# A change to a kernel

A Trainium2 kernel in Tile. Each change is traced through the code before it is run; then its result is given, and at the end why.

## The inputs

From the reference program:

~~~python
D_MODEL = 1024
BATCH = 1
SEQ = 256
DEPTH = 2
HEAD_DIM = 64
MOBA_HEADS = 4
DIFF_HEADS = 4
DSA_HEADS = 4
DIFF_V_DIM = 2 * HEAD_DIM
IDX_HEADS = 8
IDX_DIM = 64
MOBA_BLOCK = 256
MOBA_TOPK = 3
DSA_TOPK_MAX = 256
ROPE_THETA = 10000.0
EPS = 1e-6
Q_BLOCK = 128
MOBA_Q_CHUNK = 32
D_FF = -(-8 * D_MODEL // (3 * 256)) * 256
MOBA_W = MOBA_HEADS * HEAD_DIM
DIFF_QK_W = DIFF_HEADS * 2 * HEAD_DIM
DIFF_V_W = DIFF_HEADS * DIFF_V_DIM
DSA_W = DSA_HEADS * HEAD_DIM
IDX_Q_W = IDX_HEADS * IDX_DIM
MIX_W = MOBA_W + DIFF_V_W + DSA_W
IN_COLS = 3 * MOBA_W + 2 * DIFF_QK_W + DIFF_V_W + 3 * DSA_W + IDX_Q_W + IDX_DIM + IDX_HEADS
kernel_name = "hybrid_moba_diff_dsa_block"
_drawn_inputs = setup_inputs
def setup_inputs(seed: int = 0) -> dict:
    key = jax.random.key(seed)
    ks = jax.random.split(key, 12)
    f32 = jnp.float32
    def nrm(k, shape, scale):
        return jax.random.normal(k, shape, f32) * scale
    return {
        "x": nrm(ks[0], (BATCH, SEQ, D_MODEL), 1.0),
        "attn_norm_g": 1.0 + nrm(ks[1], (DEPTH, D_MODEL), 0.05),
        "w_in": nrm(ks[2], (DEPTH, D_MODEL, IN_COLS), D_MODEL ** -0.5),
        "q_norm_g": 1.0 + nrm(ks[3], (DEPTH, 3, HEAD_DIM), 0.05),
        "k_norm_g": 1.0 + nrm(ks[4], (DEPTH, 3, HEAD_DIM), 0.05),
        "diff_lambda": nrm(ks[5], (DEPTH, 4, HEAD_DIM), 0.1),
        "diff_subln_g": 1.0 + nrm(ks[6], (DEPTH, DIFF_V_DIM), 0.05),
        "w_out": nrm(ks[7], (DEPTH, MIX_W, D_MODEL), MIX_W ** -0.5),
        "ffn_norm_g": 1.0 + nrm(ks[8], (DEPTH, D_MODEL), 0.05),
        "w_gate": nrm(ks[9], (DEPTH, D_MODEL, D_FF), D_MODEL ** -0.5),
        "w_up": nrm(ks[10], (DEPTH, D_MODEL, D_FF), D_MODEL ** -0.5),
        "w_down": nrm(ks[11], (DEPTH, D_FF, D_MODEL), D_FF ** -0.5),
    }
def setup_inputs(seed=0):
    import zlib
    import numpy as np
    out = dict(_drawn_inputs(seed))
    spreads = {}
    factors = {}
    for name, (base, spread) in spreads.items():
        noise = np.random.default_rng([zlib.crc32(name.encode()), seed]).standard_normal(out[name].shape)
        drawn = base * np.exp(spread * noise) if base else spread * noise
        out[name] = __import__('jax').numpy.asarray(drawn.astype(out[name].dtype))
    for name, factor in factors.items():
        out[name] = (out[name] * factor).astype(out[name].dtype)
    return out
~~~

## The kernel

This version passes the check below. Parts that the changes do not touch are left out, as marked.

~~~python
import math
from contextlib import ExitStack
import concourse.bass as bass
import concourse.tile as tile
from concourse import mybir
from concourse.masks import make_identity
from concourse._compat import with_exitstack
F32 = mybir.dt.float32
F32R = mybir.dt.float32r
AF = mybir.ActivationFunctionType
OP = mybir.AluOpType
AX = mybir.AxisListType
P = 128
D = 1024
KT = D // P
S = 256
NT = S // P
HD = 64
DFF = 2816
FC = 256
NFC = DFF // FC
EPS = 1e-6
NEG = -1.0e30
NEG_IDX = -3.0e38
TOPK = S // 4
CHUNKS = {
# ... lines 27 to 35 left out
PIECE = 1024
X_FIRST = {0: [(0, 0), (1, 0)], 1: [(0, 1), (1, 1)]}
OUT_ORDER = [(0, 1), (6, 7), (2, 3), (4, 5)]
LOG=[];NAMES=[]
class Slots:
    def __init__(self, tiles):
        self.free = [(0.0, n, t) for n, t in enumerate(tiles)]
        self.index = {id(t): n for n, t in enumerate(tiles)}
    def put(self, tile_, when):
        self.free.append((when, self.index[id(tile_)], tile_))
class Event:
    def __init__(self, count=1):
        self.count, self.time = count, 0.0
    def done(self, when):
        self.count -= 1
        self.time = max(self.time, when)
class Timeline:
    LATENCY = 200.0
    SPARE = 1500.0
    SAME = {"PE": 0.0, "DMA": 0.0, "ACT": 130.0, "DVE": 120.0, "POOL": 95.0}
    def __init__(self):
        self.clock = {e: 0.0 for e in self.SAME}
        self.threads = []
        self.seq = 0
    def spawn(self, gen, rank, when=0.0):
        self.seq += 1
        th = {"gen": gen, "rank": rank, "seq": self.seq, "t": when, "eng": None, "req": None}
        self._advance(th, None)
    def _advance(self, th, value):
        try:
            th["req"] = th["gen"].send(value)
        except StopIteration:
            if th in self.threads:
                self.threads.remove(th)
            return
        if th not in self.threads:
            self.threads.append(th)
    def _rank(self, th):
        r = th["rank"]
        return (r() if callable(r) else r, th["seq"])
    def run(self):
        while self.threads:
            best = None
            for th in self.threads:
                kind, arg = th["req"]
                if kind == "wait":
                    if arg.count > 0:
                        continue
                    cand = (max(th["t"], arg.time), 0, self._rank(th), None)
                elif kind == "get":
                    if not arg.free:
                        continue
                    cand = (max(th["t"], min(arg.free)[0]), 0, self._rank(th), None)
                else:
                    opts = []
                    for eng, ns, emit in arg:
                        lat = self.SAME[eng] if eng == th["eng"] else self.LATENCY
                        start = max(self.clock[eng], th["t"] + (lat if th["eng"] else 0.0))
                        opts.append((start + ns, start, eng, ns, emit))
                    end, start, eng, ns, emit = min(
                        opts, key=lambda o: o[0] + (self.SPARE if o[2] == "DVE" else 0.0)
                    )
                    cand = (start, 1, self._rank(th), (end, eng, emit))
                if best is None or cand[:3] < best[0][:3]:
                    best = (cand, th)
            assert best is not None, "threads wait on each other"
            (start, is_op, _, act_), th = best
            if is_op:
                end, eng, emit = act_
                LOG.append((eng,self.clock[eng],end-[o for o in th["req"][1] if o[0]==eng][0][1],end,th["gen"].__name__,getattr(th["gen"].gi_yieldfrom,"__name__",""),len(NAMES)))
                emit()
                LOG[-1]+=(len(NAMES),)
                self.clock[eng] = end
                th["t"], th["eng"] = end, eng
                self._advance(th, end)
            else:
                kind, arg = th["req"]
                if kind == "wait":
                    if arg.time > th["t"]:
                        th["eng"] = "any"
                    th["t"] = max(th["t"], arg.time)
                    self._advance(th, None)
                else:
                    got = min(arg.free)
                    arg.free.remove(got)
                    if got[0] > th["t"]:
                        th["eng"] = "any"
                    th["t"] = max(th["t"], got[0])
                    self._advance(th, got[2])
@with_exitstack
def hybrid_block(
# ... lines 127 to 132 left out
    k_norm_g: bass.AP,
    diff_lambda: bass.AP,
    diff_subln_g: bass.AP,
    w_out: bass.AP,
    ffn_norm_g: bass.AP,
    w_gate: bass.AP,
    w_up: bass.AP,
# ... lines 140 to 143 left out
):
    nc = tc.nc
    class Wrap:
        def __init__(self,e): self.e=e
        def __getattr__(self,k):
            f=getattr(self.e,k)
            def g(*a,**kw):
                r=f(*a,**kw); NAMES.append(r.ins.name if hasattr(r,'ins') else getattr(r,'name',None)); return r
            return g if callable(f) else f
    class WN:
        def __getattr__(self,k):
            v=getattr(tc.nc,k)
            return Wrap(v) if k in('tensor','vector','scalar','gpsimd','sync') else v
    nc0=nc
    nc = WN()
    depth = w_in.shape[0]
    x_in = x_in[0]
    out = out[0]
    sb = ctx.enter_context(tc.tile_pool(name="sb", bufs=1))
    ps = ctx.enter_context(tc.tile_pool(name="ps", bufs=1, space=bass.MemoryType.PSUM))
    ctx.enter_context(tc.manual_schedule())
    uid = [0]
    def tile_(shape, dtype=F32, tag="t", own=True):
        uid[0] += 1
        name = f"{tag}_{uid[0]}"
        return sb.tile(shape, dtype, tag=name if own else tag, name=name)
    banks = []
    for n in range(8):
        banks.append(ps.tile([P, 512], F32, tag=f"bank{n}", name=f"bank{n}"))
    def slots(n, shape, tag):
        return Slots([tile_(shape, tag=tag) for _ in range(n)])
    def A(n, emit, sbuf=False, ap=0):
        return ("op", [("ACT", n / 1.2 + (94 if sbuf else 51) + 93 * ap, emit)])
    def V(n, emit, fast=False, ap=0):
        return ("op", [("DVE", n / (1.92 if fast else 0.96) + 66 + 61 * ap, emit)])
    def G(ns, emit):
        return ("op", [("POOL", ns, emit)])
    def T(ns, emit):
        return ("op", [("PE", ns, emit)])
    def copy_op(dst, src, n, sbuf=False, scale=None):
        ap = 0 if scale is None else 1
        def on_act():
            if scale is None:
                nc.scalar.activation(dst, src, AF.Copy)
            else:
                nc.scalar.activation(dst, src, AF.Copy, scale=scale)
        def on_dve():
            if scale is None:
                nc.vector.tensor_copy(dst, src)
            else:
                nc.vector.tensor_scalar_mul(dst, src, scale)
        a = A(n, on_act, sbuf, ap)[1]
        d = V(n, on_dve, sbuf, ap)[1]
        return ("op", a + d)
    tl = Timeline()
    BANK = Slots(banks)
    xt = [tile_([P, D], tag="x") for t in range(NT)]
    x_ready = [[Event(), Event()] for t in range(NT)]
    ident = tile_([P, P], tag="ident")
    make_identity(nc0, ident)
    ngr = 2 * depth * KT + depth
    grows = tile_([ngr, P], tag="grows")
    gcol = tile_([P, ngr], tag="gcol")
    ropes = tile_([P, NT, 2, HD], tag="ropes")
    gqk = tile_([P, 2, depth * 3 * HD], tag="gqk")
    pens = tile_([P, 2, S], tag="pens")
    nhalf = tile_([P, 8], tag="nhalf")
    nc.gpsimd.memset(nhalf, -0.5)
    warm = tile_([P, 1], tag="warm")
    nlam = tile_([P, depth], tag="nlam")
    lsum = tile_([P, 2 * depth], tag="lsum")
    RAW = slots(3, [P, 2048], "raw")
    HL = Slots([tuple(tile_([P, 2048], F32R, tag=f"w{e}") for e in "hl") for _ in range(4)])
    W2 = slots(4, [P, 512], "w2")
    QR = slots(3, [P, 8, HD], "qr")
    SM = slots(2, [P, 3 * P], "sm")
    PP = slots(5, [P, 3 * P], "p")
    ATT = Slots(["a", "b", "c"])
    PT = slots(8, [P, 3 * P], "pT")
    SMALL = slots(24, [P, 8], "small")
    hT = tuple(tile_([P, KT, S], F32R, tag=f"h{e}") for e in "HL")
    mT = tuple(tile_([P, KT, S], F32R, tag=f"m{e}") for e in "HL")
    mH, mL = mT
    rc = tile_([P, NT, 6, HD], tag="rc")
    rs = tile_([P, NT, 6, HD], tag="rs")
    iqT = tile_([P, 4, S], tag="iqT")
    ikT = tile_([P, 1, S], tag="ikT")
    sqT, skT = tile_([P, 2, S], tag="sqT"), tile_([P, 2, S], tag="skT")
    mqT, mkT = sqT, skT
    sv, mv = [[tile_([P, 256], tag="v") for t in range(NT)] for _ in range(2)]
    dv = [tile_([P, 512], tag="dv") for t in range(NT)]
    sco = [tile_([P, S], tag="sco") for t in range(NT)]
    iws = [tile_([P, 8], tag="iw") for t in range(NT)]
    rx = [tile_([P, 1], tag="rx") for t in range(NT)]
    ss2 = [tile_([P, 2], tag="ss2") for t in range(NT)]
    rq = {k: [tile_([P, 8], tag="rq") for t in range(NT)] for k in "dsm"}
    se4 = {k: [tile_([P, 4], tag="se") for t in range(NT)] for k in "sm"}
    def heads(ap):
        return ap.rearrange("p (h d) -> p h d", d=HD)
    def kspan(t):
        return P * (t + 1)
    def toks(t):
        return slice(t * P, (t + 1) * P)
    def causal_pen(t):
        return pens[:, 0, S - kspan(t) :]
    def bcast(ap, n):
        return ap.unsqueeze(2).to_broadcast([P, ap.shape[1], n])
    def quarters(b):
        return b.rearrange("p (k q) -> p k q", q=P)
    def load_cols(src, kts, c0, c1):
        w = c1 - c0
        n = len(kts) * w
        def dma(raw):
            nc.sync.dma_start(
                raw[:, :n].rearrange("p (k c) -> p k c", c=w),
                src[kts[0] * P : (kts[-1] + 1) * P, c0:c1].rearrange("(k p) c -> p k c", p=P),
            )
        return n, w, dma
    def load_gu(l, fc, kts):
        n = len(kts) * 2 * FC
        def dma(raw):
            rv = raw[:, :n].rearrange("p (k s c) -> p k s c", s=2, c=FC)
            for s, w in enumerate((w_gate, w_up)):
                nc.sync.dma_start(
                    rv[:, :, s, :],
                    w[l, kts[0] * P : (kts[-1] + 1) * P, fc * FC : (fc + 1) * FC].rearrange(
                        "(k p) c -> p k c", p=P
                    ),
                )
        return n, 2 * FC, dma
    lo4, hi4 = [0, 1, 2, 3], [4, 5, 6, 7]
    def chunk_units(l, name):
        if l == 0 and name == "idx":
            return [[0, 1], [2, 3], hi4]
        if CHUNKS[name][1] - CHUNKS[name][0] <= 256:
            return [lo4 + hi4]
        return [lo4, hi4]
    plan = []
    for l in range(depth):
        for name in CHUNKS:
            c0, c1 = CHUNKS[name]
            for kts in chunk_units(l, name):
                plan.append(((l, name, kts[0]), load_cols(w_in[l], kts, c0, c1)))
        for kts in OUT_ORDER:
            plan.append(((l, "out", kts[0]), load_cols(w_out[l], kts, 0, D)))
# ... lines 289 to 296 left out
    units = {
        key: {"n": n, "w": w, "dma": dma, "raw": Event(), "ready": Event(),
              "h": [Event() for _ in range(0, n, PIECE)]}
        for key, (n, w, dma) in plan
    }
    ahead = [0]
    def load_thread():
        for n, u in enumerate(units.values()):
            if n in X_FIRST:
                for t, hf in X_FIRST[n]:
                    cs = slice(512 * hf, 512 * hf + 512)
                    e = yield (
                        "op",
                        [("DMA", 750.0, lambda: nc.sync.dma_start(xt[t][:, cs], x_in[toks(t), cs]))],
                    )
                    x_ready[t][hf].done(e + 2000.0)
            raw = yield ("get", RAW)
            u["tile"] = raw
            t = yield ("op", [("DMA", u["n"] * 512 / 350.0, lambda: u["dma"](raw))])
            u["raw"].done(t + 2000.0)
    def pieces(n):
        return [slice(c, min(c + PIECE, n)) for c in range(0, n, PIECE)]
    def high_thread():
        for u in units.values():
            yield ("wait", u["raw"])
            u["hl"] = yield ("get", HL)
            for n, cs in enumerate(pieces(u["n"])):
                t = yield copy_op(u["hl"][0][:, cs], u["tile"][:, cs], cs.stop - cs.start, True)
                u["h"][n].done(t)
    def low_thread():
        for u in units.values():
            for n, cs in enumerate(pieces(u["n"])):
                yield ("wait", u["h"][n])
                (h, lo), raw = u["hl"], u["tile"]
                t = yield V(
                    cs.stop - cs.start,
                    lambda: nc.vector.tensor_sub(lo[:, cs], raw[:, cs], h[:, cs].bitcast(F32)),
                )
            RAW.put(raw, t)
            ahead[0] += 1
            u["ready"].done(t)
    def split_rank():
        return 5 if ahead[0] < 2 else 60
    def weight(*key):
        u = units[key]
        yield ("wait", u["ready"])
        n, w = u["n"], u["w"]
        return [v[:, :n].rearrange("p (k c) -> p k c", c=w) for v in u["hl"]]
    def drop(t, *key):
        ahead[0] -= 1
        HL.put(units[key]["hl"], t)
    def mm3(o, aT, kt, tok, w, k, cols, start, stop):
        aH, aL = aT
        wH, wL = w
        n = cols.stop - cols.start
        def emit():
            nc.tensor.matmul(o, aH[:, kt, tok], wH[:, k, cols], start=start, stop=False)
            nc.tensor.matmul(o, aH[:, kt, tok], wL[:, k, cols], start=False, stop=False)
            nc.tensor.matmul(o, aL[:, kt, tok], wH[:, k, cols], start=False, stop=stop)
        return T(3 * (max(n, 256) / 2.4 + 3), emit)
    def rsqrt_mean(dst, ssum, n, inv):
        yield G(170, lambda: nc.gpsimd.tensor_scalar(dst, ssum, inv, EPS, op0=OP.mult, op1=OP.add))
        return (
            yield G(
                290 + 166 * n, lambda: nc.gpsimd.tensor_tensor(dst, dst, nhalf[:, :n], op=OP.pow)
            )
        )
    def transposes(pairs):
        def emit():
            for o, i in pairs:
                nc.tensor.transpose(o, i, ident)
        return T(109 * len(pairs), emit)
    def norm_thread(t, hf, g0, ready):
        yield ("wait", x_ready[t][hf])
        bank = yield ("get", BANK)
        b = quarters(bank)
        yield transposes(
            [(b[:, j, :], xt[t][:, (4 * hf + j) * P : (4 * hf + j + 1) * P]) for j in range(4)]
        )
        xg = yield ("get", W2)
        xv = quarters(xg)
        g = gcol[:, g0 + 4 * hf : g0 + 4 * hf + 4]
        e = yield V(512, lambda: nc.vector.tensor_mul(xv, b, bcast(g, P)), ap=1)
        BANK.put(bank, e)
        ks = slice(4 * hf, 4 * hf + 4)
        h, lo = hT[0][:, ks, toks(t)], hT[1][:, ks, toks(t)]
        yield copy_op(h, xv, 512, True)
        e = yield V(512, lambda: nc.vector.tensor_sub(lo, xv, h.bitcast(F32)))
        W2.put(xg, e)
        ready.done(e)
    def square_thread(t, hf, both):
        yield ("wait", x_ready[t][hf])
        junk = yield ("get", W2)
        e = yield A(
            512,
            lambda: nc.scalar.activation(
                junk, xt[t][:, 512 * hf : 512 * hf + 512], AF.Square,
                accum_out=ss2[t][:, hf : hf + 1],
            ),
            True, 1,
        )
        W2.put(junk, e)
        both.done(e)
    def rx_thread(t, both, ready):
        yield ("wait", both)
        s = ss2[t]
        yield G(170, lambda: nc.gpsimd.tensor_add(s[:, 0:1], s[:, 0:1], s[:, 1:2]))
        e = yield from rsqrt_mean(rx[t], s[:, 0:1], 1, 1.0 / D)
        ready.done(e)
    def norm(g0):
        h_ready = [[Event(), Event()] for t in range(NT)]
        r_ready = [Event() for t in range(NT)]
        for t in range(NT):
            both = Event(2)
            for hf in range(2):
                tl.spawn(norm_thread(t, hf, g0, h_ready[t][hf]), 0)
                tl.spawn(square_thread(t, hf, both), 1)
            tl.spawn(rx_thread(t, both, r_ready[t]), 1)
        return h_ready, r_ready
    def residual_thread(t, hf, bank, done, ready, last):
        cs = slice(512 * hf, 512 * hf + 512)
        yield ("wait", done)
        e = yield V(512, lambda: nc.vector.tensor_add(xt[t][:, cs], xt[t][:, cs], bank))
        BANK.put(bank, e)
        ready.done(e)
        if last:
            yield ("op", [("DMA", 800.0, lambda: nc.sync.dma_start(out[toks(t), cs], xt[t][:, cs]))])
    def rope_apply(b, nh, t, cv, sv_, dst):
        w2 = yield ("get", W2)
        bb = heads(w2)
        n = nh * HD
        yield V(
            n,
            lambda: nc.vector.scalar_tensor_tensor(
                dst, b, rx[t], cv.unsqueeze(1).to_broadcast([P, nh, HD]), op0=OP.mult, op1=OP.mult
            ),
            ap=1,
        )
        def cross(a, o):
            return lambda: nc.vector.scalar_tensor_tensor(
                bb[:, :nh, a : a + 32], b[:, :, o : o + 32], rx[t],
                sv_[:, a : a + 32].unsqueeze(1).to_broadcast([P, nh, 32]),
                op0=OP.mult, op1=OP.mult,
            )
        yield V(n // 2, cross(0, 32), ap=1)
        read = yield V(n // 2, cross(32, 0), ap=1)
        e = yield V(n, lambda: nc.vector.tensor_add(dst, dst, bb[:, :nh, :]))
        W2.put(w2, e)
        return read
    def head_rstd(b, n, t, dst, done):
        w2 = yield ("get", W2)
        sq = heads(w2)[:, :n, :]
        small = yield ("get", SMALL)
        if tl.clock["ACT"] + 2000.0 < tl.clock["DVE"]:
            for h in range(n):
                e = yield A(
                    HD,
                    lambda: nc.scalar.activation(
                        sq[:, h, :], b[:, h, :], AF.Square, scale=rx[t], accum_out=small[:, h : h + 1]
# ... lines 456 to 459 left out
        else:
            e = yield A(
                n * HD, lambda: nc.scalar.activation(sq, b, AF.Square, scale=rx[t]), ap=1
            )
            done["read"].done(e)
            e = yield V(
                n * HD,
                lambda: nc.vector.tensor_reduce(small[:, :n], sq, axis=AX.X, op=OP.add),
            )
        W2.put(w2, e)
        e = yield from rsqrt_mean(dst, small[:, :n], n, 1.0 / HD)
        SMALL.put(small, e)
        if done["neg"]:
            nq = done["neg"]
            e = yield G(
                170,
                lambda: nc.gpsimd.tensor_scalar_mul(dst[:, :nq], dst[:, :nq], -(HD ** -0.5)),
            )
        done["rstd"].done(e)
    def to_pairs(src, dsts, t, done):
        bank = yield ("get", BANK)
        b = quarters(bank)
        n = src.shape[1] // 2
        yield transposes([(b[:, j, :], src[:, 2 * j : 2 * j + 2, :]) for j in range(n)])
        at = 0
        for dst in dsts:
            m = dst.shape[1]
            e = yield copy_op(dst[:, :, toks(t)], b[:, at : at + m, :], m * P)
            at += m
        BANK.put(bank, e)
        done.done(e)
    def qk_thread(t, bank, full, r_ready, parts, rstd, done, r_done):
# ... lines 492 to 494 left out
        nq = sum(p[1] for p in parts if not p[3])
        ev = {"read": Event(), "rstd": Event(), "neg": nq}
        tl.spawn(head_rstd(b, 8, t, rstd, ev), 10, max(full.time, r_ready.time))
        q = yield ("get", QR)
        for h0, nh, j, _, _ in parts:
# ... lines 500 to 502 left out
        yield ("wait", ev["read"])
        BANK.put(bank, max(read, ev["read"].time))
        for h0, nh, _, key, _ in parts:
            if key:
                yield ("wait", ev["rstd"])
                ks = slice(h0, h0 + nh)
                yield V(
                    nh * HD,
                    lambda: nc.vector.tensor_mul(q[:, ks], q[:, ks], bcast(rstd[:, ks], HD)),
                )
        own = Event()
        yield from to_pairs(q, [p[4] for p in parts], t, own)
        QR.put(q, own.time)
        done.done(own.time)
        yield ("wait", ev["rstd"])
        r_done.done(ev["rstd"].time)
    def idx_thread(t, bank, full, r_ready, done):
        yield ("wait", full)
# ... lines 521 to 529 left out
        read = yield from rope_apply(
            heads(bank[:, 0:448]), 7, t, ropes[:, t, 0], ropes[:, t, 1], q[:, 0:7, :]
        )
        BANK.put(bank, read)
        yield V(64, lambda: nc.vector.tensor_copy(q[:, 7, :], q[:, 6, :]), fast=True)
        own = Event()
        yield from to_pairs(q, [iqT[:, 1:4, :], ikT], t, own)
        QR.put(q, own.time)
        done.done(own.time)
    def sv_iq_thread(t, bank, full, r_ready, done, v_done):
        yield ("wait", full)
        yield ("wait", r_ready)
        q = yield ("get", QR)
        read = yield from rope_apply(
            heads(bank[:, 256:384]), 2, t, ropes[:, t, 0], ropes[:, t, 1], q[:, 0:2, :]
        )
        e = yield copy_op(sv[t], bank[:, 0:256], 256, scale=rx[t])
        BANK.put(bank, max(e, read))
        v_done.done(e)
        own = Event()
        yield from to_pairs(q[:, 0:2, :], [iqT[:, 0:1, :]], t, own)
        QR.put(q, own.time)
        done.done(own.time)
    def v_thread(t, bank, full, r_ready, dst, n, done):
        yield ("wait", full)
        yield ("wait", r_ready)
        e = yield copy_op(dst, bank[:, :n], n, scale=rx[t])
        BANK.put(bank, e)
        done.done(e)
    def indexer(t, ready, scored, done, rank):
# ... lines 560 to 564 left out
        for g in range(4 // per):
            for e in range(2):
                hs = [e + 2 * (g * per + i) for i in range(per)]
                rows = slice(HD * e, HD * e + HD)
                token = yield ("get", ATT)
                bank = yield ("get", BANK)
                def scores():
                    for i, h in enumerate(hs):
                        nc.tensor.matmul(
                            bank[:, i * n : (i + 1) * n], iqT[rows, h // 2, toks(t)],
                            ikT[rows, 0, :n], start=True, stop=True,
                        )
                end = yield T(per * (n * 1.69 + 2), scores)
                scored.done(end)
                rl = yield ("get", W2)
                end = yield A(
                    512, lambda: nc.scalar.activation(rl, bank, AF.Relu, scale=HD ** -0.5)
                )
                BANK.put(bank, end)
                ATT.put(token, end)
                for i, h in enumerate(hs):
                    prev = pens[:, 1, S - n :] if first else sc
                    first = False
                    end = yield V(
                        n,
                        lambda: nc.vector.scalar_tensor_tensor(
# ... lines 591 to 598 left out
        for _ in range(TOPK // 8):
# ... lines 600 to 607 left out
        end = yield V(n, lambda: nc.vector.tensor_add(sc, sc, causal_pen(t)))
        done.done(end)
    def softmax_exp(bank, token, pen_of, nrq, se):
        sm = yield ("get", SM)
# ... lines 612 to 637 left out
    def score_op(qT, kT, pair, e, bank):
        rows = slice(HD * e, HD * e + HD)
        def emit():
            for t in range(NT):
                n = kspan(t)
                nc.tensor.matmul(
                    bank[:, t * P : t * P + n], qT[rows, pair, toks(t)], kT[rows, pair, :n],
                    start=True, stop=True,
                )
        return T(216 + 432, emit)
    def probs_T(p, pT):
        bank = yield ("get", BANK)
        e = yield transposes([(bank[:, n * P : (n + 1) * P], p[:, n * P : (n + 1) * P]) for n in range(3)])
        PP.put(p, e)
        e = yield copy_op(pT, bank[:, : 3 * P], 3 * P)
        BANK.put(bank, e)
        return e
# ... lines 655 to 659 left out
        bank = yield ("get", BANK)
# ... lines 661 to 669 left out
    def pv_ops(o, pT, v, cols, t):
        nc.tensor.matmul(o, pT[:, toks(t)], v[0][:, cols], start=True, stop=t == 0)
        if t == 1:
            nc.tensor.matmul(o, pT[:, 2 * P : 3 * P], v[1][:, cols], start=False, stop=True)
    def plain_out(t, pTs, se, v, kt0, ready, used, done):
        for ev in ready:
            yield ("wait", ev)
        bank = yield ("get", BANK)
        def emit():
            for h in range(4):
                cols = slice(h * HD, (h + 1) * HD)
                pv_ops(bank[:, cols], pTs[h], v, cols, t)
        e = yield T(4 * (t + 1) * 215, emit)
        used.done(e)
        if used.count == 0:
            for pT in pTs.values():
                PT.put(pT, used.time)
        on = yield ("get", QR)
        yield V(4, lambda: nc.vector.reciprocal(se[t], se[t]))
        e = yield V(
            256,
            lambda: nc.vector.tensor_mul(on[:, 0:4], heads(bank[:, :256]), bcast(se[t], HD)),
            ap=1,
        )
# ... lines 694 to 741 left out
    def diff_out(l, t, aTs, ready, used, done):
        for ev in ready:
            yield ("wait", ev)
        bank = yield ("get", BANK)
        b = quarters(bank)
        def emit():
            for h in range(4):
                pv_ops(b[:, h, :], aTs[h], dv, slice(h * P, (h + 1) * P), t)
        e = yield T(4 * (t + 1) * 218, emit)
        used.done(e)
        if used.count == 0:
            for aT in aTs.values():
                PT.put(aT, used.time)
        w2 = yield ("get", W2)
        sq = quarters(w2)
        ro = yield ("get", SMALL)
        for h in range(4):
# ... lines 759 to 764 left out
            )
        W2.put(w2, e)
        yield from rsqrt_mean(ro[:, :4], ro[:, :4], 4, 1.0 / P)
        on = yield ("get", QR)
# ... lines 769 to 774 left out
        e = yield transposes([(b2[:, h, :], onv[:, h, :]) for h in range(4)])
        QR.put(on, e)
        subg = gcol[:, 2 * depth * KT + l : 2 * depth * KT + l + 1]
        h, lo = mH[:, 2:6, toks(t)], mL[:, 2:6, toks(t)]
        yield copy_op(h, b2, 512, scale=subg)
        e = yield V(
            512,
            lambda: nc.vector.scalar_tensor_tensor(
                lo, b2, subg, h.bitcast(F32), op0=OP.mult, op1=OP.subtract
            ),
            ap=1,
        )
        BANK.put(bank2, e)
        done.done(e)
    def glu_thread(t, bank, full, r_ready, f4, done):
        yield ("wait", full)
        yield ("wait", r_ready)
        smt = yield ("get", SM)
        sg = smt[:, 0:FC]
        yield A(
            FC, lambda: nc.scalar.activation(sg, bank[:, 0:FC], AF.Silu, scale=rx[t]), ap=1
        )
        ppt = yield ("get", PP)
        ff = ppt[:, 0:FC]
        e = yield V(
            FC,
            lambda: nc.vector.scalar_tensor_tensor(
                ff, bank[:, FC : 2 * FC], rx[t], sg, op0=OP.mult, op1=OP.mult
            ),
            ap=1,
        )
        SM.put(smt, e)
        BANK.put(bank, e)
        bank2 = yield ("get", BANK)
        b2 = quarters(bank2)
        e = yield transposes([(b2[:, k, :], ff[:, k * P : (k + 1) * P]) for k in range(2)])
        PP.put(ppt, e)
        h, lo = f4[:, 0:2, toks(t)], f4[:, 2:4, toks(t)]
        yield copy_op(h, b2[:, 0:2, :], 256)
        e = yield V(256, lambda: nc.vector.tensor_sub(lo, b2[:, 0:2, :], h.bitcast(F32)))
        BANK.put(bank2, e)
        done.done(e)
    def start_thread(loaded):
        n = depth * KT
        nc.scalar.dma_start(grows[0:n, :], attn_norm_g.rearrange("l (k p) -> (l k) p", p=P))
        nc.scalar.dma_start(grows[n : 2 * n, :], ffn_norm_g.rearrange("l (k p) -> (l k) p", p=P))
        nc.scalar.dma_start(grows[2 * n :, :], diff_subln_g)
        nc.scalar.activation(warm, nhalf[:, 0:1], AF.Exp)
        yield ("wait", x_ready[NT - 1][0])
        nc.scalar.dma_start(ropes, rope.rearrange("(t p) s d -> p t s d", p=P))
        for s, g in enumerate((q_norm_g, k_norm_g)):
            nc.scalar.dma_start(gqk[:, s, :], g.rearrange("l j d -> (l j d)").partition_broadcast(P))
        nc.scalar.dma_start(pens, causal.rearrange("s p k -> p s k"))
        loaded.done(x_ready[NT - 1][0].time + 3000.0)
    def gcol_thread():
        bank = yield ("get", BANK)
        yield T(300, lambda: nc.tensor.transpose(bank[:, :ngr], grows, ident[:ngr, :ngr]))
        e = yield V(ngr, lambda: nc.vector.tensor_copy(gcol, bank[:, :ngr]))
        BANK.put(bank, e)
        for l in range(depth):
            c = 2 * depth * KT + l
            yield V(
                1,
                lambda: nc.vector.tensor_scalar_mul(
                    gcol[:, c : c + 1], gcol[:, c : c + 1], 1.0 - lam_init(l)
                ),
            )
    def lam_init(l):
        return 0.8 - 0.6 * math.exp(-0.3 * l)
    def lambda_thread():
        w2 = yield ("get", W2)
        lamb = w2.rearrange("p (l f d) -> p l f d", l=depth, f=4)
        yield (
            "op",
            [("DMA", 800.0, lambda: nc.scalar.dma_start(
                w2, diff_lambda.rearrange("l f d -> (l f d)").partition_broadcast(P)))],
        )
        junk = yield ("get", W2)
        for l in range(depth):
            for e in range(2):
                end = yield V(
                    HD,
                    lambda: nc.vector.tensor_tensor_reduce(
                        junk[:, :HD], lamb[:, l, 2 * e, :], lamb[:, l, 2 * e + 1, :], scale=1.0,
                        scalar=0.0, op0=OP.mult, op1=OP.add,
                        accum_out=lsum[:, 2 * l + e : 2 * l + e + 1],
                    ),
                )
        W2.put(w2, end)
        W2.put(junk, end)
        yield A(4, lambda: nc.scalar.activation(lsum, lsum, AF.Exp), True)
        for l in range(depth):
            yield V(
                1,
                lambda: nc.vector.scalar_tensor_tensor(
                    nlam[:, l : l + 1], lsum[:, 2 * l + 1 : 2 * l + 2], -lam_init(l),
                    lsum[:, 2 * l : 2 * l + 1], op0=OP.add, op1=OP.subtract,
                ),
            )
    def table_thread(l, loaded, done):
        yield ("wait", loaded)
        gl = gqk[:, :, l * 3 * HD : (l + 1) * 3 * HD].rearrange("p s (j d) -> p s j d", d=HD)
        for t in range(NT):
            for s in range(2):
                js = slice(3 * s, 3 * s + 3)
                cc = ropes[:, t, 0, :].unsqueeze(1).to_broadcast([P, 3, HD])
                yield G(550, lambda: nc.gpsimd.tensor_tensor(rc[:, t, js, :], gl[:, s], cc, op=OP.mult))
                for a, b in ((0, 32), (32, 0)):
                    sn = ropes[:, t, 1, a : a + 32].unsqueeze(1).to_broadcast([P, 3, 32])
                    e = yield G(
                        330,
                        lambda: nc.gpsimd.tensor_tensor(
                            rs[:, t, js, a : a + 32], gl[:, s, :, b : b + 32], sn, op=OP.mult
                        ),
                    )
        done.done(e)
    def get_banks(n):
        got = []
        for _ in range(n):
            bank = yield ("get", BANK)
            got.append(bank)
        return got
    def project(l, name, h_ready, spawn_post, t_outer=False):
        c0, c1 = CHUNKS[name]
        w = c1 - c0
        uk = chunk_units(l, name)
        bk = yield from get_banks(NT)
        full = [Event() for _ in range(NT)]
        steps = [(u, t) for u in uk for t in range(NT)]
        if t_outer:
            steps.sort(key=lambda v: v[1])
        left = {u[0]: NT for u in uk}
        for u, t in steps:
            wt = yield from weight(l, name, u[0])
            for k, kt in enumerate(u):
                if h_ready and kt % 4 == 0:
                    yield ("wait", h_ready[t][kt // 4])
                e = yield mm3(
                    bk[t][:, :w], hT, kt, toks(t), wt, k, slice(0, w), kt == 0, kt == KT - 1
                )
            left[u[0]] -= 1
            if left[u[0]] == 0:
                drop(e, l, name, u[0])
            if kt == KT - 1:
                full[t].done(e)
                spawn_post(t, bk[t], full[t])
    def main(loaded):
        for l in range(depth):
            tables = Event()
            tl.spawn(table_thread(l, loaded, tables), 2)
            h_ready, r_ready = norm(l * KT)
            dq_k = tile_([P, 8, S], tag="dqk_f4", own=False)
            dqT, dkT = dq_k[:, 0:4, :], dq_k[:, 4:8, :]
            ev = {k: Event(n) for k, n in (
                ("iq", 4), ("isc", 0), ("sv", 2), ("d", 4), ("s", 2), ("m", 2),
                ("rd", 2), ("rdk", 2), ("rs", 2), ("rm", 2), ("dv", 2), ("mv", 2),
                ("pen", 2), ("msc", 4), ("pTs", 4), ("pTm", 4), ("aT", 4), ("us", 2), ("um", 2), ("ud", 2),
                ("mix_s", 2), ("mix_d", 2), ("mix_m", 2),
            )}
            ev["isc"] = Event(2 + 4)
            pTs, pTm, aTs = {}, {}, {}
            dkr = [tile_([P, 8], tag=f"dkr{t}", own=False) for t in range(NT)]
            yield from project(
                l, "idx", h_ready,
# ... lines 939 to 952 left out
            yield from project(
                l, "mqk", None,
                lambda t, b, f: tl.spawn(
                    qk_thread(
                        t, b, f, r_ready[t],
                        [(0, 4, 0, False, mqT), (4, 4, 3, True, mkT)], rq["m"][t], ev["m"], ev["rm"],
                    ), 10,
                ),
# ... lines 961 to 978 left out
            yield from project(
                l, "dq", None,
                lambda t, b, f: tl.spawn(
                    qk_thread(
                        t, b, f, r_ready[t], [(0, 8, 1, False, dqT)], rq["d"][t], ev["d"], ev["rd"]
                    ), 10,
                ),
# ... lines 986 to 999 left out
            yield from project(
                l, "sqk", None,
                lambda t, b, f: tl.spawn(
                    qk_thread(
                        t, b, f, r_ready[t],
                        [(0, 4, 2, False, sqT), (4, 4, 5, True, skT)], rq["s"][t], ev["s"], ev["rs"],
                    ), 10,
                ),
# ... lines 1008 to 1025 left out
            for t in range(NT):
                tl.spawn(diff_out(l, t, aTs, [ev["aT"], ev["dv"]], ev["ud"], ev["mix_d"]), 11)
            x_ready[:] = [[Event(), Event()] for t in range(NT)]
            b4 = yield from get_banks(4)
            bk = [b4[0:2], b4[2:4]]
            full = [[Event(), Event()] for t in range(NT)]
            for t in range(NT):
                for hf in range(2):
                    tl.spawn(residual_thread(t, hf, bk[t][hf], full[t][hf], x_ready[t][hf], False), 0)
            h2_ready, r2_ready = norm((depth + l) * KT)
            mixed = {6: "mix_s", 2: "mix_d", 4: "mix_d", 0: "mix_m"}
            for part in ((0, 1), (2, 3)):
# ... lines 1038 to 1054 left out
                for u in part:
                    drop(e, l, "out", OUT_ORDER[u][0])
            f4s = tile_([P, 2, 4, S], F32R, tag="dqk_f4", own=False)
            fev = [[Event() for t in range(NT)] for fc in range(NFC)]
            x_ready[:] = [[Event(), Event()] for t in range(NT)]
            bk = full = None
            def down(fcs, t):
                for fc in fcs:
                    key = (l, "down", fc)
                    wt = yield from weight(*key)
                    yield ("wait", fev[fc][t])
                    f4 = f4s[:, fc % 2]
                    order = [(k, hf) for k in range(2) for hf in range(2)]
                    if fc == NFC - 1:
                        order.sort(key=lambda v: v[1])
                    for k, hf in order:
                        e = yield mm3(
                            bk[t][hf], (f4[:, 0:2], f4[:, 2:4]), k, toks(t), wt, k,
                            slice(512 * hf, 512 * hf + 512),
                            fc == 0 and k == 0, fc == NFC - 1 and k == 1,
                        )
                        if fc == NFC - 1 and k == 1:
                            full[t][hf].done(e)
                    if t == NT - 1:
                        drop(e, *key)
            for fc in range(NFC):
                gb = []
                for t in range(NT):
                    bank = yield ("get", BANK)
                    for u in (0, 4):
                        wt = yield from weight(l, "gu", fc, u)
                        if fc == 0:
                            yield ("wait", h2_ready[t][u // 4])
                        for k in range(4):
                            e = yield mm3(
                                bank, hT, u + k, toks(t), wt, k, slice(0, 512),
                                u + k == 0, u + k == KT - 1,
                            )
                        if t == NT - 1:
                            drop(e, l, "gu", fc, u)
                    gfull = Event()
                    gfull.done(e)
                    tl.spawn(
                        glu_thread(t, bank, gfull, r2_ready[t], f4s[:, fc % 2], fev[fc][t]), 10
                    )
                if fc == 0:
                    continue
                if bk is None:
                    b4 = yield from get_banks(4)
                    bk = [b4[0:2], b4[2:4]]
                    full = [[Event(), Event()] for t in range(NT)]
                if fc < NFC - 1:
                    for t in range(NT):
                        yield from down([fc - 1], t)
                else:
                    for t in range(NT):
                        for hf in range(2):
                            tl.spawn(
                                residual_thread(
                                    t, hf, bk[t][hf], full[t][hf], x_ready[t][hf], l == depth - 1
                                ), 0
                            )
                    for t in range(NT):
                        yield from down([fc - 1, fc], t)
    loaded = Event()
    tl.spawn(start_thread(loaded), 0)
    tl.spawn(gcol_thread(), 0)
    tl.spawn(main(loaded), 50)
    tl.spawn(load_thread(), 1)
    tl.spawn(high_thread(), split_rank)
    tl.spawn(low_thread(), split_rank)
    tl.spawn(lambda_thread(), 55)
    tl.run()
_INS = [
    "x", "attn_norm_g", "w_in", "q_norm_g", "k_norm_g", "diff_lambda", "diff_subln_g",
    "w_out", "ffn_norm_g", "w_gate", "w_up", "w_down",
]
_OUTS = [((1, 256, 1024), "float32")]
def _tables():
    import numpy as np
    inv = (1.0 / np.power(10000.0, np.arange(0, HD, 2, dtype=np.float64) / HD)).astype(np.float32)
    ang = (np.arange(S, dtype=np.float32)[:, None] * inv[None, :]).astype(np.float64)
    c, s = np.cos(ang), np.sin(ang)
    rope = np.stack(
        [np.concatenate([c, c], 1), np.concatenate([-s, s], 1)], axis=1
    ).astype(np.float32)
    blk = np.tril(np.ones((P, P), bool))
    keep = np.concatenate([np.ones((P, P), bool), blk], axis=1)
    causal = np.stack(
        [np.where(keep, 0.0, NEG), np.where(keep, 0.0, NEG_IDX)]
    ).astype(np.float32)
    return {"rope": rope, "causal": causal}
def kernel(**inputs):
    import numpy as _np
    import concourse.bacc as _bacc
    import concourse.tile as _tile
    from concourse import mybir as _mybir
    from concourse.bass_utils import run_bass_kernel_spmd as _run
    nc = _bacc.Bacc("TRN2", target_bir_lowering=False, num_devices=1)
    arrays, args = {}, []
    named = {n: _np.ascontiguousarray(inputs[n]) for n in _INS}
    named.update(_tables())
    for name, a in named.items():
        arrays[f"in_{name}_dram"] = a
        args.append(
            nc.dram_tensor(f"in_{name}_dram", a.shape, _mybir.dt.from_np(a.dtype), kind="ExternalInput").ap()
        )
    for i, (shape, dtype) in enumerate(_OUTS):
        dt = _mybir.dt.from_np(_np.dtype(dtype))
        args.append(nc.dram_tensor(f"out_{i}_dram", shape, dt, kind="ExternalOutput").ap())
    with _tile.TileContext(nc) as tc:
        hybrid_block(tc, *args)
    r = _run(nc, [arrays], core_ids=[0])
    return r.results[0]["out_0_dram"]
~~~

## The check

Each version is built for the chip and then run in the instruction-level simulator with its race detector on. The run must end, and the outputs must be finite and agree with the reference within bounds. A version can fail by a data race, a semaphore race, a deadlock, NaN or inf, wrong values, a read of memory that it has not written, or a refusal by the build. The simulator fills memory that was never written with NaN and refuses most reads of bytes that still belong to an earlier tile. Tile gives a tile its slot at its first write; tiles of one tag take their slots in the order in which the code first writes them, while other ready work may be reordered; a deadlock over slots is found when the kernel is built. The race detector takes semaphore waits and drains, with what follows from them, as order. Queue order serves between TensorE's matmuls and transposes, except in the row-tile case below; on another engine it does not order a compute instruction's write after an earlier compute instruction's read, whatever the distance. It also counts as data races, when nothing orders them, two engines on one PSUM bank and 32-partition quadrant, reads included; two matmuls from different row tiles of one tiling mode into one bank and quadrant; and two Pool instructions in which different Q7 cores both read or both write the same 16 partitions, the cores being counted from each operand's start partition. A wait on an engine's compute instruction covers its earlier compute instructions. Most reads of SBUF or PSUM bytes last written under another tensor's name are refused, padding included.

## Change 1, to the kernel above

~~~diff
--- before.py
+++ after.py
@@ -196,13 +196,16 @@
         d = V(n, on_dve, sbuf, ap)[1]
         return ("op", a + d)
     tl = Timeline()
+    gains = [Event(), Event()]
     BANK = Slots(banks)
     xt = [tile_([P, D], tag="x") for t in range(NT)]
     x_ready = [[Event(), Event()] for t in range(NT)]
     ident = tile_([P, P], tag="ident")
     make_identity(nc0, ident)
     ngr = 2 * depth * KT + depth
-    grows = tile_([ngr, P], tag="grows")
+    grows = tile_([depth * KT, P], tag="grows")
+    grows2 = tile_([ngr - depth * KT, P], tag="grows2")
+    lamb = tile_([P, depth, 4, HD], tag="dqk_f4", own=False)
     gcol = tile_([P, ngr], tag="gcol")
     ropes = tile_([P, NT, 2, HD], tag="ropes")
     gqk = tile_([P, 2, depth * 3 * HD], tag="gqk")
@@ -376,6 +379,7 @@
         xg = yield ("get", W2)
         xv = quarters(xg)
         g = gcol[:, g0 + 4 * hf : g0 + 4 * hf + 4]
+        yield ("wait", gains[g0 >= depth * KT])
         e = yield V(512, lambda: nc.vector.tensor_mul(xv, b, bcast(g, P)), ap=1)
         BANK.put(bank, e)
         ks = slice(4 * hf, 4 * hf + 4)
@@ -817,38 +821,47 @@
     def start_thread(loaded):
         n = depth * KT
         nc.scalar.dma_start(grows[0:n, :], attn_norm_g.rearrange("l (k p) -> (l k) p", p=P))
-        nc.scalar.dma_start(grows[n : 2 * n, :], ffn_norm_g.rearrange("l (k p) -> (l k) p", p=P))
-        nc.scalar.dma_start(grows[2 * n :, :], diff_subln_g)
         nc.scalar.activation(warm, nhalf[:, 0:1], AF.Exp)
         yield ("wait", x_ready[NT - 1][0])
         nc.scalar.dma_start(ropes, rope.rearrange("(t p) s d -> p t s d", p=P))
         for s, g in enumerate((q_norm_g, k_norm_g)):
             nc.scalar.dma_start(gqk[:, s, :], g.rearrange("l j d -> (l j d)").partition_broadcast(P))
         nc.scalar.dma_start(pens, causal.rearrange("s p k -> p s k"))
-        loaded.done(x_ready[NT - 1][0].time + 3000.0)
-    def gcol_thread():
+        nc.scalar.dma_start(grows2[0:n, :], ffn_norm_g.rearrange("l (k p) -> (l k) p", p=P))
+        nc.scalar.dma_start(grows2[n:, :], diff_subln_g)
+        nc.scalar.dma_start(
+            lamb.rearrange("p l f d -> p (l f d)"),
+            diff_lambda.rearrange("l f d -> (l f d)").partition_broadcast(P),
+        )
+        loaded.done(x_ready[NT - 1][0].time + 6000.0)
+    def warm_up(n):
         bank = yield ("get", BANK)
-        yield T(300, lambda: nc.tensor.transpose(bank[:, :ngr], grows, ident[:ngr, :ngr]))
-        e = yield V(ngr, lambda: nc.vector.tensor_copy(gcol, bank[:, :ngr]))
+        def emit():
+            for _ in range(n):
+                nc.tensor.transpose(bank[:, 0:P], ident, ident)
+        yield T(3000.0, emit)
+        BANK.put(bank, 3000.0)
+    def gcol_thread(rows, c0, start, done):
+        yield ("wait", start)
+        n = rows.shape[0]
+        bank = yield ("get", BANK)
+        yield T(110, lambda: nc.tensor.transpose(bank[:, :n], rows, ident[:n, :n]))
+        e = yield V(n, lambda: nc.vector.tensor_copy(gcol[:, c0 : c0 + n], bank[:, :n]))
         BANK.put(bank, e)
-        for l in range(depth):
-            c = 2 * depth * KT + l
-            yield V(
-                1,
-                lambda: nc.vector.tensor_scalar_mul(
-                    gcol[:, c : c + 1], gcol[:, c : c + 1], 1.0 - lam_init(l)
-                ),
-            )
+        if c0:
+            for l in range(depth):
+                c = 2 * depth * KT + l
+                yield V(
+                    1,
+                    lambda: nc.vector.tensor_scalar_mul(
+                        gcol[:, c : c + 1], gcol[:, c : c + 1], 1.0 - lam_init(l)
+                    ),
+                )
+        done.done(e)
     def lam_init(l):
         return 0.8 - 0.6 * math.exp(-0.3 * l)
-    def lambda_thread():
-        w2 = yield ("get", W2)
-        lamb = w2.rearrange("p (l f d) -> p l f d", l=depth, f=4)
-        yield (
-            "op",
-            [("DMA", 800.0, lambda: nc.scalar.dma_start(
-                w2, diff_lambda.rearrange("l f d -> (l f d)").partition_broadcast(P)))],
-        )
+    def lambda_thread(start):
+        yield ("wait", start)
         junk = yield ("get", W2)
         for l in range(depth):
             for e in range(2):
@@ -860,7 +873,6 @@
                         accum_out=lsum[:, 2 * l + e : 2 * l + e + 1],
                     ),
                 )
-        W2.put(w2, end)
         W2.put(junk, end)
         yield A(4, lambda: nc.scalar.activation(lsum, lsum, AF.Exp), True)
         for l in range(depth):
@@ -1117,13 +1129,18 @@
                     for t in range(NT):
                         yield from down([fc - 1, fc], t)
     loaded = Event()
+    early = Event()
+    early.done(4500.0)
+    tl.clock["DMA"] = 2100.0
+    tl.spawn(warm_up(28), 0)
+    tl.spawn(gcol_thread(grows, 0, early, gains[0]), 0)
     tl.spawn(start_thread(loaded), 0)
-    tl.spawn(gcol_thread(), 0)
+    tl.spawn(gcol_thread(grows2, depth * KT, loaded, gains[1]), 9)
     tl.spawn(main(loaded), 50)
     tl.spawn(load_thread(), 1)
     tl.spawn(high_thread(), split_rank)
     tl.spawn(low_thread(), split_rank)
-    tl.spawn(lambda_thread(), 55)
+    tl.spawn(lambda_thread(loaded), 8)
     tl.run()
 _INS = [
     "x", "attn_norm_g", "w_in", "q_norm_g", "k_norm_g", "diff_lambda", "diff_subln_g",
~~~

### Trace

1. Hunks in order.
   - `gains = [Event(), Event()]`: two model events, no hardware semaphore.
   - `grows` becomes `[16,128]`; new `grows2` `[18,128]`; new `lamb` `[128,2,4,64]` F32 under tag `dqk_f4` (bufs=1, shared with `dq_k`, `f4s`).
   - `norm_thread`: waits for a gain event before reading `gcol`, holding a bank and a W2 slot.
   - `start_thread`: gain, subln and lambda DMAs move behind `x_ready[1][0]`; `loaded` is 3000 later in the model.
   - `warm_up(28)`: 28 identity transposes into one bank.
   - `gcol_thread(rows, c0, start, done)`: two instances, columns 0:16 and 16:34.
   - `lambda_thread(start)`: its DMA and one W2 slot are gone.
   - Spawns: `early` at 4500, DMA model clock at 2100, ranks 0, 9, 8.

2. What order do the instructions take? Under `manual_schedule` the generator order is the program order, and Tile derives semaphores from it. The essential question is whether each write is emitted before its read. `spawn` calls `_advance`, so a generator runs to its first yield at once. `gcol_thread(grows, ...)` is spawned first but stops at `yield ("wait", start)`. `start_thread`, spawned next, emits `dma_start(grows[0:n, :])` before `tl.run()`. The transpose of `grows` therefore follows its DMA in program order, and Tile places the wait.

3. Shapes, with depth=2, KT=8, ngr=34. `grows[0:16]` covers all 16 rows. `grows2[0:16]` takes ffn gains and `grows2[16:]` takes the two subln rows, 18 in total. The transposes are `bank[:, :16]` with `ident[:16,:16]` and `bank[:, :18]` with `ident[:18,:18]`. The copies write `gcol` 0:16 and 16:34. The scaling is under `if c0`, so it runs once, on columns 32 and 33, after the copy. Same column layout as before. `rows.shape` is taken on a tile, as `dst.shape[1]` is on `ikT`.

4. Does each norm wait for the right half? `norm(l * KT)` gives g0 = 0, 8, so index False, `gains[0]`. `norm((depth + l) * KT)` gives 16, 24, so True, `gains[1]`. Largest column read: 24+4+4 = 32, exclusive, inside ffn gains. Every norm read follows its writer.

5. Can the threads starve one another for banks? At time 0 `warm_up` takes bank0 and main takes bank1 and bank2 through `get_banks(NT)`. At 4500 the first `gcol_thread` takes bank3. The half-0 x DMAs end at 2850 and 3600, so `x_ready[0][0]` and `x_ready[1][0]` are 4850 and 5600; the norms take their banks later, four at most. Sum 1+2+1+4 = 8, and bank0 is back anyway. The four norm threads may hold all four W2 slots while waiting, but the first `gcol_thread` needs no W2. It fires `gains[0]`, and they proceed. `gains[1]` needs a bank after `loaded`, at 11600; the norms of layer 0's attention do not wait on it. No circle.

6. `diff_out` reads `subg = gcol[:, 32 + l]` without waiting on `gains[1]`. Could it be emitted before the second `gcol_thread`? That thread is ready at 11600 with rank 9, and wins ties against main (50) and the post threads (10, 11). `diff_out` waits for `aT` and `dv`, after the idx, mqk and dq chunks, each full 512-wide chunk costing about 6000 of model DMA time. The margin is tens of microseconds, so the column is written and scaled first.

7. `lamb`: the DMA in `start_thread` fills all 512 elements per partition through the rearranged view, before `loaded.done`. `lambda_thread` waits for `loaded`, so the reads follow and Tile adds the completion wait. The names are right: the reads go through the same tile.

8. Slot sharing. `dq_k`'s `tile_()` call happens when main is spawned, before `lamb` is written. Is that harmful? The slot goes by first write, not by call. `lamb` is first written at model time 5600; `dq_k` is first written by the `dq` chunk's `to_pairs`, which needs its weights. `lambda_thread` is ready at 11600, rank 8, needing one W2 slot and four short DVE operations. It precedes the `dq` chunk, behind idx and mqk (mqk weights arrive beyond about 19000). `lamb`'s last reader is thus emitted before `dq_k`'s first writer, and the release is backward in program order. Were it otherwise, the slot could deadlock.

9. Stale bytes in that slot: `dq_k` is read only after `ev["d"]`, counted 4, and `to_pairs` writes `toks(0)` and `toks(1)` for every pair on all partitions. The same slot was already recycled from `f4s` in layer 1. `lamb` uses only 2 KiB of the 8 KiB.

10. `warm_up`: inputs and output are fp32 128x128; `ident` was built before. The 28 writes repeat one region of bank0 on TensorE; the Trainium skill's PSUM page says MATMULs start and complete in program order, so these writes land in issue order. Nobody reads them. The next user of bank0 begins with its own TensorE writes before any read. Different row tiles? The warm-up spans all 128 rows; the 16- and 18-row transposes start at row 0, and no two row tiles of one mode meet here.

11. Later `loaded` delays `table_thread` to about 11600, finishing near 17600. The wait on `tables` lies in a left-out line (none is printed), so it cannot be quoted. By model time the mqk chunk cannot be full before its weights arrive past 19000, so `rc` and `rs` are emitted first regardless. `ropes` DMAs are emitted at 5600; the first `rope_apply` needs `full`, which needs x half 1 loaded after that.

12. `nlam` readers are in left-out lines of the diff heads; the writes are emitted before the dq chunk, so the attention that follows it comes later.

13. SBUF space is tight. Bytes per partition: x 8192; ident, grows, gcol, ropes, gqk, pens 7304; raw 24576; w 65536; w2 8192; qr 6144; sm 3072; p 7680; pT 12288; small 768; hT and mT 32768; rc, rs 6144; iqT, ikT 5120; sqT, skT 4096; sv, mv 4096; dv 4096; sco 2048; dqk_f4 8192; tiny tiles about 470. The sum is 210780, about 211040 with small tiles padded to 32. `grows2` adds 512, giving about 211550 against about 212,800. `lamb` adds nothing, being smaller than `dq_k`. It fits by about 1.3 KB, short of any tile in unseen lines.

14. Operand rules: the moved DMAs leave on `nc.scalar` without cast; `grows2[16:]` starts at partition 16, but only a DMA writes there. PE reads from partition 0. The removed `W2.put(w2, end)` goes with the removed get, so slots balance.

15. Weighing: no fault follows from the printed lines. The riskiest new access is `lamb` in the `dqk_f4` slot, closed by `lambda_thread(loaded)` at rank 8 with `start_thread` filling it before `loaded.done`. The remaining risk is the tight SBUF total and unseen lines. The forecast is a pass.

Verdict before the run: it passes the check (chance of passing: 88 in 100).

### Result

The version passed the check.

## Why change 1 passed

A near version read memory that it had not written, or went out of bounds:

~~~text
RuntimeError: Attempt to read data for sbuf tensor gcol_7_81 (id: 12) accessed memory that's uninitialized
~~~

From that version to this one:

~~~diff
--- before.py
+++ after.py
@@ -197,4 +197,5 @@
         return ("op", a + d)
     tl = Timeline()
+    gains = [Event(), Event()]
     BANK = Slots(banks)
     xt = [tile_([P, D], tag="x") for t in range(NT)]
@@ -379,4 +380,5 @@
         xv = quarters(xg)
         g = gcol[:, g0 + 4 * hf : g0 + 4 * hf + 4]
+        yield ("wait", gains[g0 >= depth * KT])
         e = yield V(512, lambda: nc.vector.tensor_mul(xv, b, bcast(g, P)), ap=1)
         BANK.put(bank, e)
@@ -840,5 +842,5 @@
         yield T(3000.0, emit)
         BANK.put(bank, 3000.0)
-    def gcol_thread(rows, c0, start):
+    def gcol_thread(rows, c0, start, done):
         yield ("wait", start)
         n = rows.shape[0]
@@ -856,4 +858,5 @@
                     ),
                 )
+        done.done(e)
     def lam_init(l):
         return 0.8 - 0.6 * math.exp(-0.3 * l)
@@ -1128,9 +1131,10 @@
     loaded = Event()
     early = Event()
-    early.done(4600.0)
+    early.done(4500.0)
+    tl.clock["DMA"] = 2100.0
     tl.spawn(warm_up(28), 0)
-    tl.spawn(gcol_thread(grows, 0, early), 0)
+    tl.spawn(gcol_thread(grows, 0, early, gains[0]), 0)
     tl.spawn(start_thread(loaded), 0)
-    tl.spawn(gcol_thread(grows2, depth * KT, loaded), 9)
+    tl.spawn(gcol_thread(grows2, depth * KT, loaded, gains[1]), 9)
     tl.spawn(main(loaded), 50)
     tl.spawn(load_thread(), 1)
~~~

The weak place is `gcol`: under `tc.manual_schedule()` the order in which the generators emit is the program order, so a reader emitted before its writer gets no wait at all.

In the near version the DMA clock started at 0. `x_ready[0][0]` was 750 + 2000 = 2750, the norm transposes ran on PE from 3000 (after `warm_up`) to 3436, and `tensor_mul(xv, b, bcast(g, P))` could be emitted at 3636. The copy into `gcol` could not come before 4600 + 200 + 110 + 200 = 5110, since the model adds 200 after the wait and again between engines. The message names `gcol` as uninitialized; this `tensor_mul` is the likely reader.

Here `yield ("wait", gains[g0 >= depth * KT])` blocks that emission until `done.done(e)`, which follows the emitted copy. g0 = 0 and 8 select columns 0:16; g0 = 16 and 24 select the second half. `tl.clock["DMA"] = 2100.0` also moves the first x half to 4850, so the model times alone now put the copy (4500 + 200 + 110 + 200 = 5010) before the multiply (4850 + 200 + 436 + 200 = 5686); the event makes it certain. The deciding rule comes from the code and the message.

`lamb` in slot `dqk_f4` holds because `lambda_thread(loaded)` emits its reads at about 11600, before the `dq` writes.

On a chip. No chip run of this version is shown, and a pass in the simulator leaves that open.

The trace in hindsight. The forecast was right. Step 4 decided it: both values of the index select the thread that writes the columns read, and the event fires after the emitted copy. It did not say that without the wait the model times could reverse the order, which the near version shows.

Step 1 is false: "`loaded` is 3000 later in the model". The constant grows by 3000, but `x_ready[1][0]` also moves from 3500 to 5600, so `loaded` goes from 6500 to 11600, 5100 later.

Steps 6, 8 and 11 use chunk widths and an order from the left-out `CHUNKS`; step 12 rests on left-out `nlam` readers. The pass settles the `subg` order, the `dqk_f4` slot, the table order and the space total of step 13 in the checker.

To carry over. When a hand-run scheduler emits the program order and a change delays a load or its copy, check that each reader of that tile waits on an event fired after the writer is emitted, and does not depend on modelled times alone.
